# A change to a kernel

A Trainium2 kernel in raw Bass. Each change is traced through the code before it is run; then its result is given, and at the end why.

## The inputs

From the reference program:

~~~python
D_MODEL = 1024
BATCH = 1
SEQ = 256
DEPTH = 2
N_META = 16
LEAD = 128
PAD = LEAD - N_META
Q_BLOCK = 128
CHUNK = 64
EPS = 1e-6
NEG_INF = -1e30
MLA_HEADS = 8
MLA_Q_LORA = 256
MLA_KV_LORA = 128
MLA_NOPE = 64
MLA_ROPE = 32
MLA_V = 64
MLA_QK = MLA_NOPE + MLA_ROPE
MLA_VW = MLA_HEADS * MLA_V
ROPE_THETA = 10000.0
GLA_HEADS = 4
GLA_DK = 64
GLA_DV = 128
GLA_KW = GLA_HEADS * GLA_DK
GLA_VW = GLA_HEADS * GLA_DV
GLA_GATE_RANK = 16
GLA_GATE_NORM = 16.0
HGRN_HEADS = 4
HGRN_DK = 128
HGRN_DV = 128
HGRN_KW = HGRN_HEADS * HGRN_DK
HGRN_VW = HGRN_HEADS * HGRN_DV
N_BRANCH = 3
IN_SPLITS = (MLA_Q_LORA, MLA_KV_LORA, MLA_ROPE, GLA_KW, GLA_KW, GLA_VW, GLA_GATE_RANK, GLA_VW, HGRN_KW, HGRN_KW, HGRN_VW, HGRN_VW, N_BRANCH * D_MODEL)
IN_COLS = sum(IN_SPLITS)
D_FF = 2816
N_EXPERTS = 8
TOP_K = 2
D_EXPERT = 3584
MOE_BLOCK = 128
N_DENSE = (DEPTH + 1) // 2
N_MOE = DEPTH // 2
kernel_name = 'hybrid_mla_gla_hgrn2_moe_block'
~~~

The reference program's inputs, by name, type and shape:

~~~text
x: float32 [1, 256, 1024]
meta_tokens: float32 [16, 1024]
attn_norm: float32 [2, 1024]
w_in: float32 [2, 1024, 7088]
mla_cq_norm: float32 [2, 256]
w_mla_uq: float32 [2, 256, 768]
mla_ckv_norm: float32 [2, 128]
w_mla_ukv: float32 [2, 128, 1024]
mla_q_norm: float32 [2, 96]
mla_k_norm: float32 [2, 96]
w_gla_g2: float32 [2, 16, 256]
b_gla_g: float32 [2, 256]
gla_o_norm: float32 [2, 128]
hgrn_lower_bounds: float32 [2, 512]
hgrn_o_norm: float32 [2, 128]
w_mla_o: float32 [2, 512, 1024]
w_gla_o: float32 [2, 512, 1024]
w_hgrn_o: float32 [2, 512, 1024]
w_out: float32 [2, 1024, 1024]
ffn_norm: float32 [2, 1024]
w_ff_gate: float32 [1, 1024, 2816]
w_ff_up: float32 [1, 1024, 2816]
w_ff_down: float32 [1, 2816, 1024]
w_router: float32 [1, 1024, 8]
b_router: float32 [1, 8]
w_exp_gate: float32 [1, 8, 1024, 3584]
w_exp_up: float32 [1, 8, 1024, 3584]
w_exp_down: float32 [1, 8, 3584, 1024]
~~~

## The kernel

This version passes the check below. Parts that the changes do not touch are left out, as marked.

~~~python
from contextlib import ExitStack
import concourse.bass as bass
import numpy as np
from concourse import mybir
F32, F32R, I32 = mybir.dt.float32, mybir.dt.float32r, mybir.dt.int32
ALU = mybir.AluOpType
ACT = mybir.ActivationFunctionType
AX = mybir.AxisListType
P = 128
D = 1024
KD = D // P
META = 16
SEQ = 256
T = META + SEQ
DEPTH = 2
EPS = 1e-6
NEG = -1e30
GUARD = 40.0
HEADS, NOPE, ROPE, VDIM = 8, 64, 32, 64
QK = NOPE + ROPE
CH = 64
NCH = 5
LP = NCH * CH
OFF = CH - META
GLA_DK = 64
FF = 2816
NF = FF // P
NE = 8
DE = 3584
SWAP = np.roll(np.arange(ROPE), ROPE // 2)
COL = dict(dq=0, dkv=256, kr=384, gq=416, gk=672, gv=928, gd=1440, r=1456,
           hq=1968, hf=2480, hi=2992, hg=3504, gate=4016)
BLOCKS = ((0, META), (META, P), (META + P, P))
RAW, HI, LOOK, LOOK_LO = 6, 4, 3, 2
MRAW, MHI, MLOOK = 7, 6, 4
EC = 512
N_BL = DE // EC
GU = 4 * N_BL
N_DN = DE // P // 2
ITEM = GU + N_DN
NEXT_AT, LOCATE_AT, GATHER_AT = 11, 13, 34
OWN = 9
PCOL = {}
def param_columns():
    at = 0
    for name, n in (("attn", 8), ("ffn", 8), ("cq", 2), ("ckv", 1), ("qn", 1), ("kn", 1), ("bg", 2),
                    ("glao", 1), ("hgrno", 1), ("lb", 4)):
        PCOL[name] = at
        at += n
    return at
NPAR = param_columns()
def chunk_cols(c):
    if c == 0:
        return slice(OFF, CH), slice(0, META)
    return slice(c * CH, (c + 1) * CH), slice(META + (c - 1) * CH, META + c * CH)
def live(layer, kind):
    return slice(META if layer == DEPTH - 1 and kind in ("gate", "r", "hg", "wo", "wout") else 0, T)
def layer_jobs(layer):
    def run(kind, *which):
        return [(kind, i) for i in which]
# ... lines 61 to 70 left out
def ff_jobs(layer):
    jobs = []
    for f in range(NF):
        jobs += [("fg", f), ("fu", f)]
    jobs += [("fd", 3 * m + j) for m in range(8) for j in range(3)]
    return [(layer, k, i) for k, i in jobs]
def tile_shape(kind, i):
    if kind == "wo":
        return 4, 256
    if kind == "fd":
        return min(8, NF - 8 * (i % 3)), P
    return KD, P
# ... lines 83 to 109 left out
def mla_steps(layer):
    out = [("ss", 0), ("vm", 0)]
    for h in range(0, HEADS, 2):
        for s in ("qk", "nrm", "sc", "rc", "pt"):
            out += [(s, h), (s, h + 1)]
        out += [("pv", h + 1)]
    return [(layer, s, i) for s, i in out + [("ot", t) for t in range(4)]]
# ... lines 117 to 132 left out
LATE = dict(ss=(0, 1), vm=(1, 0), qk=(0, 1), nrm=(0, 1), sc=(2, 1), rc=(1, 0), pt=(1, 1), pv=(0, 1),
# ... lines 134 to 158 left out
        for engine, late in zip(shares, (0, *LATE.get(s[1], (0, 0)))):
            shares[engine].setdefault(slot + late, []).append(s)
    return jobs, shares
def bass_hybrid_trunk(nc, A, out):
    jobs, shares = build_schedule()
    NG = len(jobs)
# ... lines 165 to 176 left out
    def J(layer, kind, i):
        return of_job[place[(layer, kind, i)]]
    PE_PART = {"ss", "vm", "qk", "nrm", "sc", "pt", "pv", "gz", "vt", "kt", "ds", "a", "o", "n"}
    ACT_PART = {"ss", "vm", "qk", "nrm", "sc", "rc", "pt", "ot", "gz", "pre", "scan", "mul1", "mul2", "vt", "o"}
    DVE_PART = {"ss", "qk", "nrm", "sc", "rc", "pt", "pv", "ot", "gz", "scan", "mul1", "mul2", "mul3", "kt",
# ... lines 182 to 184 left out
    MLA_NAMES = {"ss", "vm", "qk", "nrm", "sc", "rc", "pt", "pv", "ot"}
    for e, (engine, have) in enumerate(zip(shares, (PE_PART, ACT_PART, DVE_PART))):
# ... lines 187 to 191 left out
    def N(where, name, i, engine):
        return number[(where, name, i)][("pe", "act", "dve").index(engine)]
    ORDER = {1: 0, 2: 1, 0: 2}
    def mixed_by(layer, b, m):
        return 16 * layer + 8 * (ORDER[b] - 1) + m + 1
    def heads_of(unit):
        return 4 if unit % 3 == 0 else 2
    with ExitStack() as ctx:
        def sb(name, shape, dt=F32, c=ctx):
            return c.enter_context(nc.sbuf_tensor(name, shape, dt))
        def sem(name):
            return ctx.enter_context(nc.semaphore(name))
        bank = [ctx.enter_context(nc.psum_tensor(f"bank{i}", [P, 512], F32)) for i in range(8)]
# ... lines 205 to 207 left out
        C = sb("C", [P, A["consts"].shape[1]])
# ... lines 209 to 213 left out
        def gate_of(b, m):
            return (O[:, m // 4, m % 4, :], mixed[:, m, :], gt[:, m, :])[b]
# ... lines 216 to 229 left out
        UH = sb("UH", [P, KD, T], F32R, mix)
        UL = sb("UL", [P, KD, T], F32R, mix)
        ez = sb("ez", [P, 2, T], c=mix)
        tok = ExitStack()
        OH = sb("OH", [P, 4, T], F32R, tok)
        OL = sb("OL", [P, 4, T], F32R, tok)
        Q, K, G, B, X, QE, KE = (sb(n, [P, 2, LP], c=tok) for n in ("Q", "K", "G", "B", "X", "QE", "KE"))
# ... lines 237 to 239 left out
        VT = sb("VT", [P, 4, T], c=tok)
        V = sb("V", [P, 2, 512], c=tok)
        V0 = sb("V0", [META, 512], c=tok)
        KLT = sb("KLT", [P, 4, 256], c=tok)
        S = sb("S", [P, 4, 4, P], c=tok)
        AT = sb("AT", [P, 2, T], c=tok)
        AT_RT = sb("AT_RT", [P, 2, T], c=tok)
# ... lines 247 to 249 left out
        O = sb("O", [P, 2, 4, T], c=tok)
# ... lines 251 to 264 left out
        OT = sb("OT", [P, 4, T], c=tok)
        tok.close()
        dense = ExitStack()
        HH = sb("HH", [P, NF, T], F32R, dense)
        HL = sb("HL", [P, NF, T], F32R, dense)
# ... lines 270 to 276 left out
        utok = sb("utok", [P, 2, D])
# ... lines 278 to 280 left out
        ysb = sb("ysb", [P, D])
        xtok = sb("xtok", [P, D])
# ... lines 283 to 289 left out
        MC = sb("MC", [P, P * 3])
# ... lines 291 to 302 left out
        tk = sb("tk", [P, 4])
        next_row, this_row = sb("next_row", [P, 1], I32), sb("this_row", [P, 1], I32)
        next_w, this_w = sb("next_w", [P, 1]), sb("this_w", [P, 1])
        u_rows = nc.dram_tensor("u_rows", (3 * P, D), F32, kind="Internal").ap()
        y_rows = nc.dram_tensor("y_rows", (3 * P, D), F32, kind="Internal").ap()
# ... lines 308 to 327 left out
        moe_const, turned_u, turned_h = sem("moe_const"), sem("turned_u"), sem("turned_h")
        u_whole, u_hi = sem("u_whole"), sem("u_hi")
        utok_made, acc_loaded = sem("utok_made"), sem("acc_loaded")
        logits_ready, router_diff, router_exp = sem("logits_ready"), sem("router_diff"), sem("router_exp")
        logits_moved = sem("logits_moved")
        chosen, ranked, items_ready = sem("chosen"), sem("ranked"), sem("items_ready")
        sel_ready, marks_made, oh_made, located = sem("sel_ready"), sem("marks_made"), sem("oh_made"), sem("located")
        next_made, this_made, rows_landed = sem("next_made"), sem("this_made"), sem("rows_landed")
        u_stored, h_stored, y_added, rows_added = sem("u_stored"), sem("h_stored"), sem("y_added"), sem("rows_added")
        row_step = sem("row_step")
        x_gathered, xh_made, xl_made = sem("x_gathered"), sem("xh_made"), sem("xl_made")
        mhi_made, mlo_made, chunk_done = sem("mhi_made"), sem("mlo_made"), sem("chunk_done")
        first_lo_made = sem("first_lo_made")
        sg_made, h_made, h_turned, hh_made, hl_made = (
            sem("sg_made"), sem("h_made"), sem("h_turned"), sem("hh_made"), sem("hl_made"))
        y_left, y_right, item_step = sem("y_left"), sem("y_right"), sem("item_step")
        out_stored = sem("out_stored")
        class Steps:
            def __init__(self, eng, s):
                self.eng, self.s, self.n = eng, s, 0
            def __call__(self, ins):
                ins.then_inc(self.s, 1)
                self.n += 1
            def wait(self):
                self.eng.wait_ge(self.s, self.n)
        def drained(eng, o):
            eng.wait_ge(bank_free[o % 2], o // 2 + 1)
        def tile_source(layer, kind, i):
            r, c = tile_shape(kind, i)
            return A["w_dense"][place[(layer, kind, i)], :, 0:r * c].rearrange("p (r c) -> p r c", r=r), (r, c)
        def expert_chunk(e, k):
            return A["w_exp"][bass.ds(e, 1), k, :, :].rearrange("o p c -> (o p) c")
        last_out = of_job[-1]["out"]
        norm_before = {g for g, (_, k, i) in enumerate(jobs) if g and i == 0 and k in ("dq", "fg")}
# ... lines 362 to 375 left out
        def _(sp):
            sp.dma_start(vtok[0:META, 0:2, :], A["meta_tokens"].rearrange("t (k c) -> t k c", k=2)).then_inc(meta_landed, 16)
            sp.dma_start(C[:, 0:2 * P], A["consts"][:, 0:2 * P]).then_inc(meta_landed, 16)
            for half in range(2):
                f = slice(half * (D // 2), (half + 1) * (D // 2))
                sp.dma_start(x_in[:, :, f], A["x"][0, :, f].rearrange("(b p) d -> p b d", p=P)).then_inc(x_landed[half], 16)
            sp.dma_start(par[:], A["params"]).then_inc(par_landed, 16)
            for g, (layer, kind, i) in enumerate(jobs):
                if g == 2:
                    sp.dma_start(C[:, 2 * P:], A["consts"][:, 2 * P:]).then_inc(const_landed, 16)
                if kind == "gk" and i == 0:
                    if layer:
                        drained(sp, J(layer, "dq", 0)["out"] - 1)
                        drained(sp, J(layer, "dq", 0)["out"] - 2)
                    sp.dma_start(wuq[:], A["w_uq"][layer]).then_inc(small_landed, 16)
                    sp.dma_start(wukv[:], A["w_ukv"][layer]).then_inc(small_landed, 16)
                    sp.dma_start(wg2[:], A["w_gla_g2"][layer]).then_inc(small_landed, 16)
                if g >= RAW:
                    sp.wait_ge(stream_done, of_job[g - RAW]["part"] + of_job[g - RAW]["parts"])
                src, (r, c) = tile_source(layer, kind, i)
                sp.dma_start(raw[g % RAW][:, 0:r * c].rearrange("p (r c) -> p r c", r=r), src).then_inc(landed[g % RAW], 16)
            last_wo = J(DEPTH - 1, "wo", 3)
            sp.wait_ge(stream_done, last_wo["part"] + last_wo["parts"])
            sp.wait_ge(mix_done, 16 * DEPTH)
            sp.dma_start(MC[:], A["moe_consts"]).then_inc(moe_const, 16)
            sp.dma_start(wr[:], A["w_router"][0].rearrange("(k p) e -> p k e", p=P)).then_inc(moe_const, 16)
            sp.dma_start(brb[:], A["b_router"][0:1, :].broadcast_to([P, NE])).then_inc(moe_const, 16)
            def load_chunk(e, k):
                sp.dma_start(mraw[k % MRAW][:], expert_chunk(e, k)).then_inc(mlanded[k % MRAW], 16)
            for k in range(MRAW):
                load_chunk(0, k)
            sp.wait_ge(zeroed, 2)
            sp.dma_start(u_rows[SEQ:SEQ + P, :], xtok[:]).then_inc(u_stored, 16)
            sp.dma_start(y_rows[SEQ:SEQ + P, :], xtok[:]).then_inc(h_stored, 16)
            sp.wait_ge(utok_made, 4)
            sp.dma_start(u_rows[0:SEQ, :].rearrange("(b p) d -> p b d", p=P), utok[:]).then_inc(u_stored, 16)
            sp.wait_ge(acc_loaded, 4)
            sp.dma_start(y_rows[0:SEQ, :].rearrange("(b p) d -> p b d", p=P), acc[:]).then_inc(h_stored, 16)
            sp.wait_ge(items_ready, 2)
            n_items = sp.value_load(nit_i[0:1, 0:1], min_val=1, max_val=12)
            n_before = sp.value_load(nit_i[0:1, 1:2], min_val=0, max_val=11)
            with nc.Fori(0, n_before, engines=bass.OrderedEngineSet([sp.engine]), hint_back_edge=True) as i:
                e = sp.value_load(it_i[0:1, bass.ds(i, 1)], min_val=0, max_val=NE - 1)
                for k in range(MRAW, ITEM):
                    sp.wait_ge(chunk_done, i * ITEM + (k - MRAW + 1))
                    load_chunk(e, k)
                e = sp.value_load(it_i[0:1, bass.ds(i + 1, 1)], min_val=0, max_val=NE - 1)
                for k in range(MRAW):
                    sp.wait_ge(chunk_done, i * ITEM + (ITEM + k - MRAW + 1))
                    load_chunk(e, k)
            e = sp.value_load(it_i[0:1, bass.ds(n_before, 1)], min_val=0, max_val=NE - 1)
            for k in range(MRAW, ITEM):
                sp.wait_ge(chunk_done, n_before * ITEM + (k - MRAW + 1))
                load_chunk(e, k)
            sp.wait_ge(y_added, n_items * 16)
            sp.dma_start(out[0].rearrange("(p r) d -> p (r d)", p=P),
                         y_rows[0:SEQ, :].rearrange("(p r) d -> p (r d)", p=P)).then_inc(out_stored, 16)
            sp.wait_ge(out_stored, 16)
        @block.gpsimd
        def _(pool):
            for g, (layer, kind, i) in enumerate(jobs):
                if g in squares_at and squares_at[g][1]:
                    phase, m = squares_at[g]
                    pool.wait_ge(norm_sq, KD * phase + m + 1)
                    if m > 1:
                        pool.wait_ge(sq_added, (KD - 2) * (phase - 1) + m - 1)
                    pool.tensor_tensor(gt[:, 0, :], gt[:, 0, :], gt[:, m, :], ALU.add).then_inc(sq_added, 1)
                if kind == "wo" and ORDER[i // 4] > 0:
                    for half in range(2):
                        b, m = i // 4, 2 * (i % 4) + half
                        o = J(layer, kind, i)["out"] + half
                        drained(pool, o)
                        drained(pool, J(layer, "wo", 4 + i % 4)["out"] + half)
                        if ORDER[b] == 2:
                            pool.wait_ge(mix_done, mixed_by(layer, 2, m))
                        c = live(layer, kind)
                        pool.tensor_tensor(mixed[:, m, c], mixed[:, m, c], gate_of(b, m)[:, c], ALU.add).then_inc(mix_done, 1)
            pool.wait_ge(norm_r, len(norm_before) + 2)
            pool.memset(xtok[:], 0.0).then_inc(zeroed, 1)
            pool.wait_ge(mhi_made, 1)
            pool.tensor_tensor(mlo[0][:], mraw[0][:], mhi[0][:].bitcast(F32), ALU.subtract).then_inc(first_lo_made, 1)
            pool.wait_ge(items_ready, 2)
            n_before = pool.value_load(nit_i[0:1, 1:2], min_val=0, max_val=11)
            pool.wait_ge(u_stored, 32)
            pool.wait_ge(h_stored, 32)
            pool.sem_inc(rows_added, 1)
            def next_rows(i):
                pool.wait_ge(next_made, i + 2)
                pool.wait_ge(x_gathered, i * 2 + 2)
                pool.sem_inc(row_step, 1)
                pool.indirect_dma_start(xtok[:], None, u_rows[:],
                                        bass.IndirectOffsetOnAxis(next_row[:, 0:1], 0)).then_inc(rows_landed, 16)
            def add_rows(i):
                pool.wait_ge(y_left, i + 2)
                pool.wait_ge(y_right, i + 2)
                pool.sem_inc(row_step, 1)
                pool.indirect_dma_start(y_rows[:], bass.IndirectOffsetOnAxis(this_row[:, 0:1], 0), ysb[:], None,
                                        compute_op=ALU.add).then_inc(y_added, 16)
                pool.wait_ge(y_added, i * 16 + 16)
                pool.sem_inc(rows_added, 1)
            with nc.Fori(0, n_before, engines=bass.OrderedEngineSet([pool.engine]), hint_back_edge=True) as i:
                next_rows(i)
                add_rows(i)
            next_rows(n_before)
            for k in range(MLOOK - 1):
                pool.wait_ge(chunk_done, n_before * ITEM + (ITEM + k - MRAW + 1))
                pool.memset(mraw[k % MRAW][:], 0.0).then_inc(mlanded[k % MRAW], 16)
            add_rows(n_before)
        @block.scalar
        def _(act):
            st = Steps(act, act_step)
            A_ = nc.scalar.activation
            def split_hi(g):
                layer, kind, i = jobs[g]
                n = tile_source(layer, kind, i)[1]
                n = n[0] * n[1]
                act.wait_ge(landed[g % RAW], 16 * (g // RAW + 1))
                if g >= HI:
                    act.wait_ge(stream_done, of_job[g - HI]["part"] + of_job[g - HI]["parts"])
                A_(hi[g % HI][:, 0:n], raw[g % RAW][:, 0:n], ACT.Copy).then_inc(hi_made, 1)
            def square(phase, m):
                if phase == 0:
                    act.wait_ge(h_loaded, m + 1)
                else:
                    drained(act, norm_after[phase] + m)
                A_(gt[:, m, :], hT[:, m, :], ACT.Square).then_inc(norm_sq, 1)
            def norm(phase, split=True):
                if phase:
                    square(phase, KD - 1)
                act.wait_ge(norm_sum, phase + 1)
                st(A_(rr[:], bank[2][:, 0:T], ACT.Ln, bias=eps[:, 0:1], scale=1.0 / D))
                st.wait()
                A_(rr[:], rr[:], ACT.Exp, scale=-0.5).then_inc(norm_r, 1)
                for k in range(KD if split else 0):
                    act.wait_ge(u_whole, KD * phase + k + 1)
                    A_(UH[:, k, :], mixed[:, k, :], ACT.Copy).then_inc(u_hi, 1)
            def sigmoid(x, ps, made, read):
                A_(x, ps, ACT.Relu, bias=guard[:, 0:1]).then_inc(read[0], 1)
                act.wait_ge(*read)
                st(A_(x, x, ACT.Exp, bias=guard[:, 0:1], scale=-1.0))
                st.wait()
                st(A_(x, x, ACT.Ln, bias=1.0))
                st.wait()
                A_(x, x, ACT.Exp, scale=-1.0).then_inc(made, 1)
            def evacuate(g):
                layer, kind, i = jobs[g]
# ... lines 522 to 529 left out
                if kind in ("dq", "dkv"):
                    t = i if kind == "dq" else 2
                    st(A_(dqT[:, t, :], ps, ACT.Copy))
                    A_(gt[:, t, :], ps, ACT.Square).then_inc(free, 1)
                elif kind == "gq":
                    A_(Q[:, i, OFF:LP], ps, ACT.Copy, scale=GLA_DK ** -0.5).then_inc(free, 1)
                elif kind == "gd":
                    st(A_(gdT[:], ps[0:16], ACT.Copy))
# ... lines 538 to 540 left out
                elif kind == "v":
                    A_(VT[:, i if i < 4 else (i - 4) % 2, :], ps, ACT.Copy).then_inc(free, 1)
                elif kind == "f":
                    sigmoid(X[:, i % 2, OFF:LP], ps, f_sig, (free, o // 2 + 1))
# ... lines 545 to 559 left out
            def mixture_hi(g):
                layer, kind, i = jobs[g]
                if kind == "wo" and ORDER[i // 4] == 2:
                    for m in (2 * i, 2 * i + 1):
                        act.wait_ge(mix_done, mixed_by(layer, 0, m))
                        c = live(layer, kind)
                        A_(UH[:, m, c], mixed[:, m, c], ACT.Copy).then_inc(mixed_hi, 1)
            def mla(layer, name, i):
                p = i % 2
# ... lines 569 to 571 left out
                if name == "ss":
                    st(A_(rin[:, 0, :], bank[2][:, 0:T], ACT.Ln, bias=eps[:, 0:1], scale=1.0 / 256))
                    st(A_(rin[:, 1, :], bank[3][:, 0:T], ACT.Ln, bias=eps[:, 0:1], scale=1.0 / 128))
                    st.wait()
                    A_(rin, rin, ACT.Exp, scale=-0.5).then_inc(mla_act, 1)
                elif name == "vm":
                    st(A_(vtok[0:META, 0, :], bank[4][0:META, :], ACT.Copy))
                    st(A_(vtok[:, 1, :], bank[5][:], ACT.Copy))
                    A_(vtok[:, 2, :], bank[2][:], ACT.Copy).then_inc(mla_act, 1)
                elif name == "qk":
                    if i >= 2:
# ... lines 583 to 585 left out
                elif name == "nrm":
                    st(A_(qsq[:, p, 0, :], Ma[0:QK, 0:T], ACT.Ln, bias=eps[0:QK, 0:1], scale=1.0 / QK))
                    st(A_(qsq[:, p, 1, :], Mb[0:QK, 0:T], ACT.Ln, bias=eps[0:QK, 0:1], scale=1.0 / QK))
                    st.wait()
                    A_(qsq[:, p, :, :], qsq[:, p, :, :], ACT.Exp, scale=-0.5).then_inc(mla_act, 1)
                elif name == "sc":
                    act.wait_ge(mla_dve, N(layer, "sc", i, "dve"))
# ... lines 593 to 596 left out
                elif name == "rc":
# ... lines 598 to 600 left out
                    A_(pr[0:META, p, 416:432], pr[0:META, p, 416:432], ACT.Copy,
                       scale=sm[0:META, p, 2:3]).then_inc(mla_act, 1)
                elif name == "pt":
                    A_(ptf[:, p, :], Mb[:, 0:384], ACT.Copy).then_inc(mla_act, 1)
                elif name == "ot":
                    act.wait_ge(mla_dve, N(layer, "pv", 2 * i + 1, "dve"))
                    act.wait_ge(stream_done, J(layer, "wo", 11)["part"] + 2)
                    A_(OH[:, i, :], OT[:, i, :], ACT.Copy).then_inc(mla_act, 1)
            def la(unit, name, i):
                scale = 1.0 / 16 if unit % 3 == 0 else 1.0
                layer = unit // 3
                L = bank[6 + i % 2]
# ... lines 613 to 624 left out
                elif name == "scan":
                    act.wait_ge(la_dve, N(unit, "scan", 0, "dve"))
                    st(A_(QE[:], X[:], ACT.Exp, scale=scale))
                    A_(KE[:], X[:], ACT.Exp, scale=-scale).then_inc(la_act, 1)
                elif name == "mul1":
                    act.wait_ge(la_act, N(unit, "scan", 0, "act"))
                    A_(X[:], B[:], ACT.Exp, scale=scale).then_inc(la_act, 1)
                elif name == "mul2":
                    act.wait_ge(la_dve, N(unit, "mul2", 0, "dve"))
                    st(A_(dec[:], B[:].rearrange("p t (c j) -> p t c j", j=CH)[:, :, :, CH - 1], ACT.Exp, scale=scale))
                    A_(X[:], X[:], ACT.Exp, scale=scale).then_inc(la_act, 1)
                elif name == "vt":
                    act.wait_ge(la_psum, N(unit, name, i, "pe"))
                    w = heads_of(unit) * P
                    if i == 0:
                        A_(V0[:, 0:w], L[0:META, 0:w], ACT.Copy).then_inc(la_act, 1)
                    else:
                        A_(V[:, i - 1, 0:w], L[:, 0:w], ACT.Copy).then_inc(la_act, 1)
                elif name == "o":
                    act.wait_ge(la_psum, N(unit, name, i, "pe"))
# ... lines 645 to 649 left out
                    st.wait()
                    A_(rl[:, i % 2, :], rl[:, i % 2, :], ACT.Exp, scale=-0.5).then_inc(la_act, 1)
            act.preload_act_table_set("natural_log_exp_and_others")
            for m in range(KD):
# ... lines 654 to 660 left out
            for g in range(NG):
# ... lines 662 to 668 left out
                for half in range(2):
# ... lines 670 to 675 left out
                    for s in shares["act"].get(2 * g + half, ()):
                        if s[1] in ACT_PART:
                            (mla if s[1] in MLA_NAMES else la)(*s)
            norm(phase, False)
            def expert_hi(k, landings):
                act.wait_ge(mlanded[k % MRAW], landings)
                A_(mhi[k % MHI][:], mraw[k % MRAW][:], ACT.Copy).then_inc(mhi_made, 1)
            def gathered_hi(first):
                for half in range(2):
                    act.wait_ge(x_gathered, first + half)
                    A_(xh[:, 4 * half:4 * half + 4, :].rearrange("p k s -> p (k s)"), bank[4 + half][:],
                       ACT.Copy).then_inc(xh_made, 1)
            for k in range(2):
                expert_hi(k, 16)
            for b in range(2):
                for half in range(2):
                    for n, (made, turned, to) in enumerate(((utok_made, turned_u, utok), (acc_loaded, turned_h, acc))):
                        act.wait_ge(turned, 2 * b + half + 1)
                        A_(to[:, b, half * 512:(half + 1) * 512], bank[2 * n + half][:], ACT.Copy).then_inc(made, 1)
            act.wait_ge(router_diff, 1)
            A_(top[:, :, 2], top[:, :, 2], ACT.Exp).then_inc(router_exp, 1)
            for k in range(2, MLOOK - 1):
                expert_hi(k, 16)
            act.wait_ge(items_ready, 2)
            n_items = act.value_load(nit_i[0:1, 0:1], min_val=1, max_val=12)
            act.sem_inc(sg_made, 1)
            act.sem_inc(y_left, 1)
            gathered_hi(1)
            with nc.Fori(0, n_items, engines=bass.OrderedEngineSet([act.engine]), hint_back_edge=True) as i:
                act.preload_act_table_set("silu_and_others")
                expert_hi(MLOOK - 1, i * (ITEM // MRAW) * 16 + 16)
                for k in range(ITEM):
                    act.wait_ge(chunk_done, i * ITEM + (k + 1))
                    if k % 4 == 1 and k < GU:
                        act.wait_ge(h_made, i * N_BL + (k // 4 + 1))
                        A_(sg[:], bank[0][:], ACT.Silu).then_inc(sg_made, 1)
                    if k % 4 == 2 and 6 <= k <= GU + 2:
                        j = (k - 6) // 4
                        act.wait_ge(h_turned, i * N_BL + (j + 1))
                        A_(hh[:, 4 * j:4 * j + 4, :].rearrange("p f s -> p (f s)"), bank[6][:],
                           ACT.Copy).then_inc(hh_made, 1)
                    if k == GATHER_AT + 1:
                        gathered_hi(i * 2 + 3)
                    if k == ITEM - 1:
                        act.wait_ge(this_made, i + 1)
                        act.wait_ge(rows_added, i + 1)
                        A_(ysb[:, 0:512], bank[2][:], ACT.Copy, scale=this_w[:, 0:1]).then_inc(y_left, 1)
                    if k < ITEM - 1:
                        n = k + MLOOK
                        expert_hi(n % ITEM, (i * (ITEM // MRAW) + (n // MRAW + 1)) * 16)
        @block.vector
        def _(dve):
            st = Steps(dve, dve_step)
            E = nc.vector
            TT, TS, STT, CP = E.tensor_tensor, E.tensor_scalar, E.scalar_tensor_tensor, E.tensor_copy
            def split_lo(g):
                layer, kind, i = jobs[g]
                n = tile_source(layer, kind, i)[1]
                n = n[0] * n[1]
                dve.wait_ge(hi_made, g + 1)
                TT(lo[g % RAW][:, 0:n], raw[g % RAW][:, 0:n], hi[g % HI][:, 0:n].bitcast(F32),
                   ALU.subtract).then_inc(lo_made, 1)
            def norm(phase, gain, split):
                dve.wait_ge(norm_r, phase + 1)
                for k in range(KD + 2 if split else KD):
                    if k < KD:
                        STT(mixed[:, k, :], hT[:, k, :], gain[:, k:k + 1], rr[:], ALU.mult, ALU.mult).then_inc(u_whole, 1)
                    if split and k >= 2:
                        m = k - 2
                        dve.wait_ge(u_hi, KD * phase + m + 1)
                        TT(UL[:, m, :], mixed[:, m, :], UH[:, m, :].bitcast(F32), ALU.subtract).then_inc(u_ready, 1)
            def polish(roots):
                for r, a, x, n in roots:
                    st(STT(a, r, -0.5 / n, r, ALU.mult, ALU.mult))
                st.wait()
                for r, a, x, n in roots:
                    st(STT(a, x, EPS * n, a, ALU.add, ALU.mult))
                st.wait()
                for r, a, x, n in roots:
                    st(STT(r, a, 1.5, r, ALU.add, ALU.mult))
                st.wait()
            def zero_pads():
                for t in (Q, K, G):
                    st(E.memset(t[:, :, 0:OFF], 0.0))
                st(E.memset(AT[:], 0.0))
                st(E.memset(KLT[:], 0.0))
                st(E.memset(rl[:], 0.0))
# ... lines 763 to 817 left out
            def finish(g):
# ... lines 819 to 826 left out
                if kind == "f":
# ... lines 828 to 833 left out
                    st.wait()
                    TS(K[:, t, OFF:LP], x, -1.0, 1.0, ALU.mult, ALU.add).then_inc(f_ready, 1)
                elif kind == "q":
                    dve.wait_ge(exp_made, j["exp"] + 1)
# ... lines 838 to 910 left out
            def la(unit, name, i):
                layer, u = divmod(unit, 3)
                L = bank[6 + i % 2]
# ... lines 914 to 992 left out
                elif name == "n":
                    dve.wait_ge(la_psum, N(unit, name, i, "pe"))
                    g = par[:, layer, PCOL["glao" if u == 0 else "hgrno"]:][:, 0:1]
                    where = O[:, 0, i, :] if u == 0 else O[:, 1, 2 * (u - 1) + i, :]
                    TS(where, L[:, 0:T], g, None, ALU.mult).then_inc(la_dve, 1)
            st(E.memset(guard[:], GUARD))
            E.memset(eps[:], EPS).then_inc(zeroed, 1)
# ... lines 1000 to 1025 left out
            st.wait()
            TS(lbp[:, :, 1, :], lbp[:, :, 0, :], -1.0, 1.0, ALU.mult, ALU.add).then_inc(lb_ready, 1)
            phase = 1
            for g in range(NG):
# ... lines 1030 to 1044 left out
            norm(phase, gains[phase], False)
            def expert_lo(k, made):
                dve.wait_ge(mhi_made, made)
                TT(mlo[k % MRAW][:], mraw[k % MRAW][:], mhi[k % MHI][:].bitcast(F32),
                   ALU.subtract).then_inc(mlo_made, 1)
            dve.wait_ge(logits_ready, 1)
            lgT = oh[0:NE].rearrange("p b t -> p (b t)")
            CP(lgT, bank[4][0:NE, 0:SEQ]).then_inc(logits_moved, 1)
            dve.wait_ge(logits_ready, 2)
            dve.wait_ge(moe_const, 48)
            R = lambda n: rt[:, n, :, :]
# ... lines 1056 to 1059 left out
            def pick_first(which, values, eq, sel):
                st(E.tensor_reduce(top[:, :, which:which + 1], values, AX.X, ALU.max))
                st.wait()
                st(TT(eq, values, top[:, :, which:which + 1].broadcast_to([P, 2, NE]), ALU.is_equal))
                st.wait()
                for b in range(2):
                    st(E.tensor_tensor_scan(tmp[:, b, :], eq[:, b, :], eq[:, b, :], 0.0, ALU.add, ALU.bypass))
                st.wait()
                st(STT(sel, tmp, 1.0, eq, ALU.is_equal, ALU.mult))
                st.wait()
# ... lines 1070 to 1087 left out
            st.wait()
            st(STT(gs, start.rearrange("p (o e) -> p o e", o=1).broadcast_to([P, 2, NE]), float(P),
                   bank[5][:, 0:16].rearrange("p (b e) -> p b e", b=2), ALU.mult, ALU.add))
            st.wait()
# ... lines 1092 to 1095 left out
            for b in range(2):
                st(TS(ohs[:, 0, b, :], iota, slot[:, b, 0:1], None, ALU.is_equal))
            st.wait()
            for b in range(2):
                ins = STT(sel[:, b, :], iota, slot[:, b, 1:2], ohs[:, 0, b, :].bitcast(F32), ALU.is_equal, ALU.add)
                if b == 0:
                    st(ins)
                else:
                    ins.then_inc(sel_ready, 1)
            def gathered_lo(first):
                for half in range(2):
                    dve.wait_ge(xh_made, first + half)
                    TT(xl[:, 4 * half:4 * half + 4, :].rearrange("p k s -> p (k s)"), bank[4 + half][:],
                       xh[:, 4 * half:4 * half + 4, :].rearrange("p k s -> p (k s)").bitcast(F32),
                       ALU.subtract).then_inc(xl_made, 1)
# ... lines 1111 to 1117 left out
            st.wait()
            TS(it_i[:], item_f[:], float(NE - 1), None, ALU.min).then_inc(items_ready, 1)
            st(CP(nit_i[:, 0:1], end[0:1, NE - 1:NE]))
            TS(nit_i[:, 1:2], end[0:1, NE - 1:NE], 1.0, None, ALU.subtract).then_inc(items_ready, 1)
            dve.wait_ge(router_exp, 1)
            st(TS(top[:, :, 3], top[:, :, 2], 1.0, None, ALU.add))
            st.wait()
            st(E.reciprocal(w12[:, :, 0], top[:, :, 3]))
            st.wait()
            st(TT(w12[:, :, 1], w12[:, :, 0], top[:, :, 2], ALU.mult))
            st.wait()
            w_by_choice = w12[:].rearrange("p b n -> p n b")
            st(CP(marks[:, :, :, 0], w_by_choice))
            for b in range(2):
                st(TS(ohs[:, 1, b, :], iota, slot[:, b, 1:2], None, ALU.is_equal))
            st.wait()
            TT(marks[:, :, :, 1], w_by_choice, marks[:, :, :, 0].bitcast(F32), ALU.subtract).then_inc(oh_made, 1)
            dve.sem_inc(h_made, 1)
            dve.sem_inc(hl_made, 1)
            dve.sem_inc(y_right, 1)
            dve.wait_ge(items_ready, 2)
            n_items = dve.value_load(nit_i[0:1, 0:1], min_val=1, max_val=12)
            dve.wait_ge(first_lo_made, 1)
            dve.sem_inc(mlo_made, 1)
            gathered_lo(1)
            for k in range(1, MLOOK - 1):
                expert_lo(k, k + 1)
            dve.wait_ge(located, 1)
            st(CP(tk[:], bank[7][:, 0:4]))
            st.wait()
            st(TT(next_w[:], tk[:, 0:1], tk[:, 1:2], ALU.add))
            st(STT(tk[:, 2:3], tk[:, 3:4], no_spare, tk[:, 2:3], ALU.mult, ALU.add))
            st.wait()
            TS(next_row[:], tk[:, 2:3], spare, None, ALU.add).then_inc(next_made, 1)
            with nc.Fori(0, n_items, engines=bass.OrderedEngineSet([dve.engine]), hint_back_edge=True) as i:
                expert_lo(MLOOK - 1, i * ITEM + MLOOK)
                m = 0
                def own(ins):
                    nonlocal m
                    ins.then_inc(item_step, 1)
                    m += 1
                def own_wait():
                    dve.wait_ge(item_step, i * OWN + m)
                for k in range(ITEM):
                    dve.wait_ge(chunk_done, i * ITEM + (k + 1))
                    if k % 4 == 3 and k < GU:
                        j = k // 4
                        dve.wait_ge(sg_made, i * N_BL + (j + 2))
                        dve.wait_ge(hl_made, i * N_BL + (j + 1))
                        TT(hs[:], sg[:], bank[1][:], ALU.mult).then_inc(h_made, 1)
                    if k % 4 == 2 and 6 <= k <= GU + 2:
# ... lines 1169 to 1173 left out
                    if k == NEXT_AT:
                        own(TS(slot[:, :, 0:2], slot[:, :, 0:2], float(P), None, ALU.subtract))
                        own_wait()
                        for n in range(2):
                            for b in range(2):
                                ins = TS(ohs[:, n, b, :], iota, slot[:, b, n:n + 1], None, ALU.is_equal)
                                if n + b < 2:
                                    own(ins)
                                else:
                                    ins.then_inc(oh_made, 1)
                        dve.wait_ge(rows_added, i + 1)
                        own(CP(this_row[:], next_row[:]))
                        CP(this_w[:], next_w[:]).then_inc(this_made, 1)
                        own_wait()
                    if k == LOCATE_AT + 1:
                        dve.wait_ge(located, i + 2)
                        dve.wait_ge(this_made, i + 1)
                        own(CP(tk[:], bank[7][:, 0:4]))
                        own_wait()
                        own(TT(next_w[:], tk[:, 0:1], tk[:, 1:2], ALU.add))
                        own(STT(tk[:, 2:3], tk[:, 3:4], no_spare, tk[:, 2:3], ALU.mult, ALU.add))
                        own_wait()
                        own(TS(next_row[:], tk[:, 2:3], spare, None, ALU.add))
                        own_wait()
                        dve.sem_inc(next_made, 1)
                    if k == GATHER_AT + 1:
                        gathered_lo(i * 2 + 3)
                    if k == ITEM - 1:
                        TS(ysb[:, 512:D], bank[3][:], this_w[:, 0:1], None, ALU.mult).then_inc(y_right, 1)
                    if k < ITEM - 1:
                        expert_lo((k + MLOOK) % ITEM, i * ITEM + (k + MLOOK + 1))
                assert m == OWN
        @block.tensor
        def _(pe):
            MM, TR = pe.matmul, pe.transpose
            def norm(phase):
                for k in range(KD) if phase == 0 else (KD - 2, KD - 1):
                    if phase == 0 and k == 0:
                        pe.wait_ge(h_loaded, KD)
                    ins = sum_squares(phase, k)
                ins.then_inc(norm_sum, 1)
            def sum_squares(phase, m):
                if phase and m < KD - 1:
                    pe.wait_ge(sq_added, (KD - 2) * phase)
                    return MM(bank[2][:, 0:T], ones, gt[:, 0, :], start=True, stop=False)
                pe.wait_ge(norm_sq, KD * phase + m + 1)
                return MM(bank[2][:, 0:T], ones, gt[:, m, :], start=m == 0, stop=m == KD - 1)
            def product(ps, g, k, row, xh_, xl_, first, last, c0=0):
                h, l = hi[g % HI][:, c0:c0 + P], lo[g % RAW][:, c0:c0 + P]
                MM(ps, h, xh_, start=first, stop=False)
                MM(ps, h, xl_, start=False, stop=False)
                return MM(ps, l, xh_, start=False, stop=last)
            def stream(g, half):
                layer, kind, i = jobs[g]
# ... lines 1228 to 1320 left out
            def la(unit, name, i):
                layer, u = divmod(unit, 3)
                L = bank[6 + i % 2]
# ... lines 1324 to 1445 left out
            def gather():
                for half in range(2):
                    for k in range(4):
                        for b in range(2):
                            c0 = (4 * half + k) * P
                            ins = MM(bank[4 + half][:, k * P:(k + 1) * P], utok[:, b, c0:c0 + P], sel[:, b, :],
                                     start=b == 0, stop=b == 1)
                    ins.then_inc(x_gathered, 1)
            def turn_rows():
                for half in range(2):
                    for k in range(4):
                        c0 = (4 * half + k) * P
                        ins = TR(bank[4 + half][:, k * P:(k + 1) * P], xtok[:, c0:c0 + P], ident)
                    ins.then_inc(x_gathered, 1)
            def locate():
                for n in range(2):
                    for b in range(2):
                        ins = MM(bank[7][:, 0:4], ohs[:, n, b, :], marks[:, n, b, :],
                                 start=n + b == 0, stop=n + b == 2)
                ins.then_inc(located, 1)
# ... lines 1466 to 1471 left out
            pe.wait_ge(items_ready, 2)
            n_items = pe.value_load(nit_i[0:1, 0:1], min_val=1, max_val=12)
            with nc.Fori(0, n_items, engines=bass.OrderedEngineSet([pe.engine]), hint_back_edge=True) as i:
                for k in range(ITEM):
                    pe.wait_ge(mhi_made, i * ITEM + (k + 1))
                    h, l = mhi[k % MHI], mlo[k % MRAW]
                    if k < GU:
# ... lines 1479 to 1484 left out
                            pe.wait_ge(h_made, i * N_BL + (j + 1))
                        ps = bank[up][:]
                        for r in range(4):
                            c, kt = slice(r * EC, (r + 1) * EC), 4 * half + r
                            MM(ps, xh[:, kt, :], h[:, c], start=kt == 0, stop=False)
                            MM(ps, xl[:, kt, :], h[:, c], start=False, stop=False)
                        pe.wait_ge(mlo_made, i * ITEM + (k + 1))
                        for r in range(4):
                            c, kt = slice(r * EC, (r + 1) * EC), 4 * half + r
                            ins = MM(ps, xh[:, kt, :], l[:, c], start=False, stop=kt == KD - 1)
                    else:
                        d = k - GU
                        if d % 2 == 0:
                            pe.wait_ge(hl_made, i * N_BL + (d // 2 + 2))
                        if d == 0:
                            pe.wait_ge(y_left, i + 1)
                            pe.wait_ge(y_right, i + 1)
                        for f in range(2):
                            for n in range(2):
                                c = slice(f * D + n * 512, f * D + (n + 1) * 512)
                                ps = bank[2 + n][:]
                                MM(ps, hh[:, 2 * d + f, :], h[:, c], start=d == 0 and f == 0, stop=False)
                                MM(ps, hl[:, 2 * d + f, :], h[:, c], start=False, stop=False)
                        pe.wait_ge(mlo_made, i * ITEM + (k + 1))
                        for f in range(2):
                            for n in range(2):
                                c = slice(f * D + n * 512, f * D + (n + 1) * 512)
                                ins = MM(bank[2 + n][:], hh[:, 2 * d + f, :], l[:, c],
                                         start=False, stop=d == N_DN - 1 and f == 1)
                    ins.then_inc(chunk_done, 1)
                    if k % 4 == 1 and 5 <= k <= GU + 1:
                        j = (k - 5) // 4
# ... lines 1517 to 1524 left out
                    if k == GATHER_AT:
                        pe.wait_ge(rows_landed, i * 16 + 16)
                        turn_rows()
CONSTS = [("ident", P), ("ones", P), ("cos", T), ("smask", 432), ("cmask", P),
          ("reset", LP)]
def constants():
# ... lines 1531 to 1534 left out
    half = ROPE // 2
    inv = np.float32(10000.0) ** (-np.arange(half, dtype=np.float32) / np.float32(half))
    ang = np.arange(T, dtype=np.float32)[None, :] * inv[:, None].astype(np.float32)
    c["cos"][NOPE:QK] = np.concatenate([np.cos(ang)] * 2)
    c["cos"][QK:P] = np.concatenate([-np.sin(ang), np.sin(ang)])
    for c0, q0, n in ((0, META + P, T), (T, META, META + P), (T + META + P, 0, META)):
        c["smask"][:, c0:c0 + n] = np.where(np.arange(n)[None, :] <= q0 + p[:, None], 0, NEG)
    j, i = np.arange(CH)[:, None], np.arange(CH)[None, :]
    c["cmask"][0:CH, 0:CH] = j <= i
    c["cmask"][CH:P, CH:P] = j <= i
    c["reset"][:] = (np.arange(LP) % CH != 0)[None, :]
    out = np.concatenate([c[n] for n, _ in CONSTS], 1).astype(np.float32)
    moe = np.concatenate([np.tile(np.arange(P)[None, :], (P, 1)), p[:, None] < p[None, :],
# ... lines 1548 to 1552 left out
WEIGHTS = ["w_gla_g2", "w_router", "b_router"]
def expert_chunks(a):
    gu = [np.asarray(a[n])[0].reshape(NE, 2, 4, P, N_BL, EC).transpose(0, 4, 1, 3, 2, 5)
          for n in ("w_exp_gate", "w_exp_up")]
    gu = np.stack(gu, 2).reshape(NE, GU, P, 2048)
    dn = np.asarray(a["w_exp_down"])[0].reshape(NE, N_DN, 2, P, D).transpose(0, 1, 3, 2, 4).reshape(NE, N_DN, P, 2048)
    return np.ascontiguousarray(np.concatenate([gu, dn], 1))
# ... lines 1560 to 1586 left out
def kernel(**inputs):
    import concourse.bacc as _bacc
    from concourse.bass_utils import run_bass_kernel_spmd as _run
    nc = _bacc.Bacc("TRN2", target_bir_lowering=False, num_devices=1)
    arrays = {f"in_{n}": a for n, a in lay_out(inputs).items()}
    A = {n[3:]: nc.dram_tensor(n, a.shape, mybir.dt.from_np(a.dtype), kind="ExternalInput").ap()
         for n, a in arrays.items()}
    out = nc.dram_tensor("out", (1, SEQ, D), F32, kind="ExternalOutput").ap()
    bass_hybrid_trunk(nc, A, out)
    return _run(nc, [arrays], core_ids=[0]).results[0]["out"]
~~~

## The check

Each version is built for the chip and then run in the instruction-level simulator with its race detector on. The run must end, and the outputs must be finite and agree with the reference within bounds. A version can fail by a data race, a semaphore race, a deadlock, NaN or inf, wrong values, a read of memory that it has not written, or a refusal by the build. The simulator fills memory that was never written with NaN and refuses most reads of bytes that still belong to an earlier tile.

## Change 1, to the kernel above

~~~diff
--- before.py
+++ after.py
@@ -340,8 +340,8 @@
         first_lo_made = sem("first_lo_made")
         sg_made, h_made, h_turned, hh_made, hl_made = (
             sem("sg_made"), sem("h_made"), sem("h_turned"), sem("hh_made"), sem("hl_made"))
-        y_left, y_right, item_step = sem("y_left"), sem("y_right"), sem("item_step")
-        out_stored = sem("out_stored")
+        y_half_made, item_step = sem("y_half_made"), sem("item_step")
+        out_stored, rows_stored, last_made = sem("out_stored"), sem("rows_stored"), sem("last_made")
         class Steps:
             def __init__(self, eng, s):
                 self.eng, self.s, self.n = eng, s, 0
@@ -427,10 +427,11 @@
             for k in range(MRAW, ITEM):
                 sp.wait_ge(chunk_done, n_before * ITEM + (k - MRAW + 1))
                 load_chunk(e, k)
-            sp.wait_ge(y_added, n_items * 16)
+            sp.wait_ge(rows_added, n_before + 1)
             sp.dma_start(out[0].rearrange("(p r) d -> p (r d)", p=P),
                          y_rows[0:SEQ, :].rearrange("(p r) d -> p (r d)", p=P)).then_inc(out_stored, 16)
             sp.wait_ge(out_stored, 16)
+            sp.wait_ge(rows_stored, 16)
         @block.gpsimd
         def _(pool):
             for g, (layer, kind, i) in enumerate(jobs):
@@ -466,8 +467,7 @@
                 pool.indirect_dma_start(xtok[:], None, u_rows[:],
                                         bass.IndirectOffsetOnAxis(next_row[:, 0:1], 0)).then_inc(rows_landed, 16)
             def add_rows(i):
-                pool.wait_ge(y_left, i + 2)
-                pool.wait_ge(y_right, i + 2)
+                pool.wait_ge(y_half_made, i * 2 + 4)
                 pool.sem_inc(row_step, 1)
                 pool.indirect_dma_start(y_rows[:], bass.IndirectOffsetOnAxis(this_row[:, 0:1], 0), ysb[:], None,
                                         compute_op=ALU.add).then_inc(y_added, 16)
@@ -476,11 +476,18 @@
             with nc.Fori(0, n_before, engines=bass.OrderedEngineSet([pool.engine]), hint_back_edge=True) as i:
                 next_rows(i)
                 add_rows(i)
-            next_rows(n_before)
+            pool.wait_ge(this_made, n_before + 1)
+            pool.wait_ge(x_gathered, n_before * 2 + 2)
+            pool.sem_inc(row_step, 1)
+            pool.indirect_dma_start(xtok[:], None, y_rows[:],
+                                    bass.IndirectOffsetOnAxis(this_row[:, 0:1], 0)).then_inc(rows_landed, 16)
             for k in range(MLOOK - 1):
                 pool.wait_ge(chunk_done, n_before * ITEM + (ITEM + k - MRAW + 1))
                 pool.memset(mraw[k % MRAW][:], 0.0).then_inc(mlanded[k % MRAW], 16)
-            add_rows(n_before)
+            pool.wait_ge(last_made, 2)
+            pool.wait_ge(out_stored, 16)
+            pool.indirect_dma_start(out[0], bass.IndirectOffsetOnAxis(this_row[:, 0:1], 0), utok[:, 0, :], None,
+                                    bounds_check=SEQ - 1, oob_is_err=False).then_inc(rows_stored, 16)
         @block.scalar
         def _(act):
             st = Steps(act, act_step)
@@ -699,7 +706,7 @@
             act.wait_ge(items_ready, 2)
             n_items = act.value_load(nit_i[0:1, 0:1], min_val=1, max_val=12)
             act.sem_inc(sg_made, 1)
-            act.sem_inc(y_left, 1)
+            act.sem_inc(y_half_made, 2)
             gathered_hi(1)
             with nc.Fori(0, n_items, engines=bass.OrderedEngineSet([act.engine]), hint_back_edge=True) as i:
                 act.preload_act_table_set("silu_and_others")
@@ -719,7 +726,9 @@
                     if k == ITEM - 1:
                         act.wait_ge(this_made, i + 1)
                         act.wait_ge(rows_added, i + 1)
-                        A_(ysb[:, 0:512], bank[2][:], ACT.Copy, scale=this_w[:, 0:1]).then_inc(y_left, 1)
+                        for half in range(2):
+                            A_(ysb[:, half * 512:(half + 1) * 512], bank[2 + half][:], ACT.Copy,
+                               scale=this_w[:, 0:1]).then_inc(y_half_made, 1)
                     if k < ITEM - 1:
                         n = k + MLOOK
                         expert_hi(n % ITEM, (i * (ITEM // MRAW) + (n // MRAW + 1)) * 16)
@@ -1134,13 +1143,12 @@
             TT(marks[:, :, :, 1], w_by_choice, marks[:, :, :, 0].bitcast(F32), ALU.subtract).then_inc(oh_made, 1)
             dve.sem_inc(h_made, 1)
             dve.sem_inc(hl_made, 1)
-            dve.sem_inc(y_right, 1)
             dve.wait_ge(items_ready, 2)
             n_items = dve.value_load(nit_i[0:1, 0:1], min_val=1, max_val=12)
             dve.wait_ge(first_lo_made, 1)
             dve.sem_inc(mlo_made, 1)
             gathered_lo(1)
-            for k in range(1, MLOOK - 1):
+            for k in range(1, MLOOK - 2):
                 expert_lo(k, k + 1)
             dve.wait_ge(located, 1)
             st(CP(tk[:], bank[7][:, 0:4]))
@@ -1150,7 +1158,8 @@
             st.wait()
             TS(next_row[:], tk[:, 2:3], spare, None, ALU.add).then_inc(next_made, 1)
             with nc.Fori(0, n_items, engines=bass.OrderedEngineSet([dve.engine]), hint_back_edge=True) as i:
-                expert_lo(MLOOK - 1, i * ITEM + MLOOK)
+                for k in (MLOOK - 2, MLOOK - 1):
+                    expert_lo(k, i * ITEM + (k + 1))
                 m = 0
                 def own(ins):
                     nonlocal m
@@ -1198,11 +1207,15 @@
                         dve.sem_inc(next_made, 1)
                     if k == GATHER_AT + 1:
                         gathered_lo(i * 2 + 3)
-                    if k == ITEM - 1:
-                        TS(ysb[:, 512:D], bank[3][:], this_w[:, 0:1], None, ALU.mult).then_inc(y_right, 1)
-                    if k < ITEM - 1:
+                    if k < ITEM - 2:
                         expert_lo((k + MLOOK) % ITEM, i * ITEM + (k + MLOOK + 1))
                 assert m == OWN
+            dve.wait_ge(rows_landed, n_items * 16)
+            dve.wait_ge(u_stored, 32)
+            for half in range(2):
+                f = slice(half * 512, (half + 1) * 512)
+                dve.wait_ge(y_half_made, n_items * 2 + (half + 1))
+                TT(utok[:, 0, f], ysb[:, f], xtok[:, f], ALU.add).then_inc(last_made, 1)
         @block.tensor
         def _(pe):
             MM, TR = pe.matmul, pe.transpose
@@ -1497,8 +1510,7 @@
                         if d % 2 == 0:
                             pe.wait_ge(hl_made, i * N_BL + (d // 2 + 2))
                         if d == 0:
-                            pe.wait_ge(y_left, i + 1)
-                            pe.wait_ge(y_right, i + 1)
+                            pe.wait_ge(y_half_made, i * 2 + 2)
                         for f in range(2):
                             for n in range(2):
                                 c = slice(f * D + n * 512, f * D + (n + 1) * 512)
~~~

### Trace

1. Hunks in order.
- Semaphores: `y_left`, `y_right` become `y_half_made`; `rows_stored`, `last_made` are new.
- SP tail: waits `rows_added` at `n_before + 1` instead of `y_added`; adds a wait on `rows_stored`.
- Pool `add_rows`: one wait, `y_half_made` at `i * 2 + 4`.
- Pool tail: `next_rows(n_before)` becomes a gather of `y_rows` into `xtok` through `this_row`; the last `add_rows` becomes a scatter of `utok[:, 0, :]` into `out[0]`, bounded at 255.
- ACT: primes `y_half_made` by 2; writes both halves of `ysb` from banks 2 and 3.
- DVE: `y_right` priming and the bank 3 product are gone; the low half of chunk 2 moves to the item start; a tail adds `ysb` and `xtok` into `utok`.
- PE: at `d == 0`, one wait, `i * 2 + 2`.

2. `y_half_made` counts. ACT primes 2, then adds 2 per item. PE item 0 asks 2 (priming), item 1 asks 4 (both halves of item 0). Pool `add_rows(0)` asks 4, and `add_rows(i)` asks 2i+4, the value after item i. The DVE tail asks 2n+1 and 2n+2: before the last item the count is 2n, so these are its first and second half. All increments come from ACT in order, and the priming precedes them, so each value has one meaning. Correct.

3. Bank 3 is now read by ACT. At `k == ITEM - 1` ACT has waited `chunk_done` at 42(i+1), so the PE writes of banks 2 and 3 are finished. The next write waits `y_half_made` at 2(i+1)+2, after both reads. DVE no longer touches bank 3. ScalarE may read PSUM and write SBUF, and the [P, 1] `scale` form was already in use. `ysb` is overwritten only after `rows_added` at i+1, when the previous add has landed. Closed.

4. What did the removed `y_right` waits carry besides `ysb`? Pool reads `this_row` in `add_rows`. It now learns of it through ACT, which waits `this_made` at i+1 before writing `ysb`. `this_row` is copied by `own(CP(this_row...))`, just before the copy of `this_w` that increments `this_made`. The Trainium skill says the VectorE queue is strict FIFO and that an engine-attached update fires on completion; it also warns that a same-engine reader without a semaphore can see stale data, but the reader here is another engine behind a semaphore. The code signals `nit_i` identically: column 0 uses `st`, column 1 raises `items_ready`. The rewrite of `this_row` in item i+1 waits `rows_added` at i+2, after `y_added`. No gap appears.

5. `next_row` on the removed path: DVE rewrites it in item i+1 after `rows_added` at i+2. That follows `y_half_made`, which follows `chunk_done` of chunk 41, which follows PE's `rows_landed` wait at chunk 34. So the gather that read it is over.

6. DVE low halves: ITEM = 28 + 14 = 42, MLOOK = 4. Before the loop: `sem_inc` for chunk 0 and chunk 1, count 2. Item start: chunks 2 and 3, count 4, waiting `mhi_made` at 3 and 4. Then k = 0..39 yields chunks 4..41 and next 0, 1: 40 more, 42 per item. PE chunk 2 asks 42i+3, met at the item start. After the last item the count is 42n+2, with nobody left to ask.

7. Does that delay break slots or hang? Next-item chunk 2 uses `mlo[2]`, last used by chunk 37, which is done. `mhi[2]` is next taken by chunk 8, when ACT has seen `chunk_done` for chunk 4, hence chunk 2's low half is read. `mraw[2]` is reloaded with chunk 9 only after chunk 2 is done. The high half of next chunk 2 comes from ACT at k = 40; chunk 3 comes after ACT's k = 41, which needs `rows_added` at i+1, already owed to the earlier add. In the final item Pool's zeroed slots are read only by ACT, behind `mlanded`. No cycle.

8. Final gather. `this_made` at n_before+1 is raised by DVE at k = 11 of the last item, after `rows_added` at n_before+1, which Pool has already given. `x_gathered` at 2·n_before+2 means the previous `xtok` reads are over. For n_before = 0, `u_stored` and `h_stored` at 32 cover the zero stores from `xtok` and the writes of `y_rows`. For larger n_before, `add_rows` waited `y_added`, so the gather reads complete sums. It raises `rows_landed` to 16n; PE at chunk 34 asks exactly that, so the turn does not hang. What it turns is y data for an item that never runs.

9. SP copy. `rows_added` at n_before+1 comes from Pool after all earlier adds, or from the priming after the initial stores. `y_rows` is then never written again, since the last add is gone. Its concurrent gather is read against read. Pool scatters only after `out_stored` at 16, so writes to `out` are ordered, and SP holds the end until `rows_stored`.

10. DVE tail operands. `xtok`: `rows_landed` at 16n. `ysb`: step 2. Is `utok` free? Its store is covered by `u_stored` at 32; PE's `gather` is covered through `x_gathered`, ACT's `xh_made` and `gathered_lo`. All are F32 in SBUF from partition 0. Pool waits `last_made` at 2 before reading.

11. Scatter values. Real rows receive the sum of prior additions plus the last expert part, the same sum as before. Unused slots carry spare rows, which fall at or above 256 if `spare` holds the row of the zeroed block; its definition is left out. Those indices exceed `SEQ - 1` and are skipped without error. The skill warns that repeated indices in one scatter lose writes; one item holds one expert's tokens, so live rows are distinct.

12. The scatter lacks the `sem_inc(row_step, 1)` that precedes the others. No printed line waits on `row_step`, and this scatter's waits are immediates, so no ordering is lost. One more semaphore in total is a small growth.

13. Weighing: no fault found. The riskiest new access is the scatter into `out[0]` over rows SP has just copied; `pool.wait_ge(out_stored, 16)` closes it, with `pool.wait_ge(last_made, 2)` for its source. Residual doubt lies in the builder's handling of the bounded scatter. The forecast is a pass.

Verdict before the run: it passes the check (chance of passing: 83 in 100).

### Result

The version passed the check.

## Why change 1 passed

A near version failed with a data race:

~~~text
PsumBankConflict: PSUM bank conflict (core 0): DVE READ(bank2) and the earlier Activation READ(bank2) both use PSUM bank 2, partitions 0-31, and nothing orders them: the earlier instruction is Activation instruction #1524 and engine DVE is only synchronized with Activation instructions through #1522.
Prior Instruction I-4047 : ACT Activation wait:S[rows_added]>=R[Activation_tmp_4043] out=[dt.float32@ysb_set:[[1024, 128], [1, 512]]] in=[dt.float32@bank2_set:[[512, 128], [1, 512]], 0, dt.float32@this_w_set:[[1, 128], [1, 1]], 0] func=ActivationFunctionType.Copy  update:S[y_half_made]++1
[cut]
~~~

From that version to this one:

~~~diff
--- before.py
+++ after.py
@@ -1212,9 +1212,9 @@
                 assert m == OWN
             dve.wait_ge(rows_landed, n_items * 16)
-            dve.wait_ge(this_made, n_items)
             dve.wait_ge(u_stored, 32)
             for half in range(2):
                 f = slice(half * 512, (half + 1) * 512)
-                STT(utok[:, 0, f], bank[2 + half][:], this_w[:, 0:1], xtok[:, f], ALU.mult, ALU.add).then_inc(last_made, 1)
+                dve.wait_ge(y_half_made, n_items * 2 + (half + 1))
+                TT(utok[:, 0, f], ysb[:, f], xtok[:, f], ALU.add).then_inc(last_made, 1)
         @block.tensor
         def _(pe):
~~~

The weakest place is the new tail on the Vector engine, which needs the scaled product that ACT reads out of banks 2 and 3. Here the tail takes `ysb[:, f]`, behind `dve.wait_ge(y_half_made, n_items * 2 + (half + 1))`. ACT primes the count with 2 and adds 2 per item, so it stands at 2n before the last item's halves; 2n+1 and 2n+2 are those two halves. No PSUM is read in the tail.

In the near version the tail read `bank[2 + half][:]` itself, after `rows_landed`, `this_made` and `u_stored`. None of these is raised by ACT's last evacuation. Its last `chunk_done` wait covers PE's writes, not ACT's reads. The message names that pair: DVE READ(bank2) against I-4047, the ACT Copy that increments `y_half_made`, with DVE synchronized only through #1522 while the ACT read is #1524.

The deciding rule is in the message and a skill page alike: two engines on one bank and quadrant conflict even when both read. The skill page measured ScalarE-read with VectorE-read raising the error on trn2; a chip run of the near version was not run. In the kernel before the change ACT read bank 2 and DVE bank 3, so the banks kept them apart.

The trace in hindsight. The forecast was right. Step 2 decided it, with step 10's "`ysb`: step 2"; step 13 called the scatter riskiest, while the near failure lay in the tail's source.

Step 7 is false: "Pool's zeroed slots are read only by ACT". DVE keeps `if k < ITEM - 2`, so at k = 38 and 39 of the last item `expert_lo` reads `mraw[0]` and `mraw[1]`, behind `mhi_made`; only slot 2 is left to ACT alone. The order still holds, since ACT waited `mlanded` first.

Step 11 rests on the left-out definition of `spare` and on unprinted routing lines. The pass settles, for the simulator, its doubt about the bounded scatter; a chip run was not run.

To carry over. When a tail on one engine takes over a result that another engine evacuates from PSUM, check that its waits cover that evacuation: a wait covering only the matmuls leaves two reads of one bank unordered.
